# A change to a kernel

A Trainium2 kernel in Tile for eight cores. Each change is traced through the code before it is run; then its result is given, and at the end why.

## The inputs

From the reference program:

~~~python
D_MODEL = 1024
BATCH = 1
SEQ = 1024
DEPTH = 1
HEAD_DIM = 64
ROPE_THETA = 10000.0
NORM_EPS = 1e-6
NEG_INF = -1e30
BIG = 1e4
NSA_HEADS = 8
NSA_KV_HEADS = 2
NSA_GROUP = NSA_HEADS // NSA_KV_HEADS
CMP_BLOCK = 32
CMP_STRIDE = 16
CMP_HIDDEN = 256
SLC_BLOCK = 64
SLC_TOPN = 8
SLC_LOCAL = 2
WINDOW = 512
NSA_QCHUNK = 64
DSA_HEADS = 8
IDX_HEADS = 4
IDX_DIM = 64
DSA_TOPK_MAX = 256
DSA_QCHUNK = 128
D_FF = -(-8 * D_MODEL // (3 * 256)) * 256
IN_SPLIT = (
    NSA_HEADS * HEAD_DIM,
    NSA_KV_HEADS * HEAD_DIM,
    NSA_KV_HEADS * HEAD_DIM,
    NSA_KV_HEADS * HEAD_DIM,
    NSA_KV_HEADS * HEAD_DIM,
    NSA_KV_HEADS * HEAD_DIM,
    NSA_KV_HEADS * HEAD_DIM,
    3 * NSA_HEADS,
    DSA_HEADS * HEAD_DIM,
    HEAD_DIM,
    HEAD_DIM,
    IDX_HEADS * IDX_DIM,
    IDX_DIM,
    IDX_HEADS,
    2 * D_MODEL,
)
D_IN = sum(IN_SPLIT)
kernel_name = 'hybrid_nsa_dsa_gated_block'
_drawn_inputs = setup_float32
def setup_float32(seed: int = 0) -> dict:
    key = jax.random.key(0)
    ks = jax.random.split(key, 17)
    f32 = jnp.float32
    def w(k, shape, fan_in):
        return jax.random.normal(k, shape, f32) * fan_in ** -0.5
    def gain(k, shape):
        return 1.0 + 0.05 * jax.random.normal(k, shape, f32)
    return {
        'x': jax.random.normal(ks[0], (BATCH, SEQ, D_MODEL), f32),
        'norm_mix': gain(ks[1], (DEPTH, D_MODEL)),
        'w_in': w(ks[2], (DEPTH, D_MODEL, D_IN), D_MODEL),
        'cmp_pos_k': 0.1 * jax.random.normal(ks[3], (DEPTH, CMP_BLOCK, HEAD_DIM), f32),
        'cmp_w1_k': w(ks[4], (DEPTH, CMP_BLOCK * HEAD_DIM, CMP_HIDDEN), CMP_BLOCK * HEAD_DIM),
        'cmp_w2_k': w(ks[5], (DEPTH, CMP_HIDDEN, HEAD_DIM), CMP_HIDDEN),
        'cmp_pos_v': 0.1 * jax.random.normal(ks[6], (DEPTH, CMP_BLOCK, HEAD_DIM), f32),
        'cmp_w1_v': w(ks[7], (DEPTH, CMP_BLOCK * HEAD_DIM, CMP_HIDDEN), CMP_BLOCK * HEAD_DIM),
        'cmp_w2_v': w(ks[8], (DEPTH, CMP_HIDDEN, HEAD_DIM), CMP_HIDDEN),
        'w_branch_nsa': w(ks[9], (DEPTH, NSA_HEADS * HEAD_DIM, D_MODEL), NSA_HEADS * HEAD_DIM),
        'w_branch_dsa': w(ks[10], (DEPTH, DSA_HEADS * HEAD_DIM, D_MODEL), DSA_HEADS * HEAD_DIM),
        'w_out': w(ks[11], (DEPTH, D_MODEL, D_MODEL), D_MODEL),
        'norm_ffn': gain(ks[12], (DEPTH, D_MODEL)),
        'w_gate': w(ks[13], (DEPTH, D_MODEL, D_FF), D_MODEL),
        'w_up': w(ks[14], (DEPTH, D_MODEL, D_FF), D_MODEL),
        'w_down': w(ks[15], (DEPTH, D_FF, D_MODEL), D_FF),
        'norm_final': gain(ks[16], (D_MODEL,)),
    }
def setup_float32(seed=0):
    import zlib
    import numpy as np
    out = dict(_drawn_inputs(seed))
    spreads = {}
    factors = {'norm_mix': 3.323, 'cmp_pos_k': 8.0, 'cmp_pos_v': 3.856, 'norm_ffn': 3.703}
    for name, (base, spread) in spreads.items():
        noise = np.random.default_rng([zlib.crc32(name.encode()), seed]).standard_normal(out[name].shape)
        drawn = base * np.exp(spread * noise) if base else spread * noise
        out[name] = __import__('jax').numpy.asarray(drawn.astype(out[name].dtype))
    for name, factor in factors.items():
        out[name] = (out[name] * factor).astype(out[name].dtype)
    return out
def setup_inputs():
    return {k: jnp.asarray(v).astype(jnp.bfloat16) for k, v in setup_float32(0).items()}
~~~

## The kernel

This version passes the check below. Parts that the changes do not touch are left out, as marked.

~~~python
import ml_dtypes
import numpy as np
from concourse import bass, mybir
F32 = mybir.dt.float32
F16 = mybir.dt.float16
BF = mybir.dt.bfloat16
U16 = mybir.dt.uint16
I32 = mybir.dt.int32
AF = mybir.ActivationFunctionType
OP = mybir.AluOpType
AX = mybir.AxisListType
NEG = -30000.0
S = 1024
TOPK = 256
def input_shard_spec():
    return {}
def _tables():
    half = 32
    inv = (10000.0 ** (-np.arange(half, dtype=np.float32) / half)).astype(np.float32)
    ang = np.arange(S, dtype=np.float32)[:, None] * inv[None, :]
    cs = np.concatenate([np.cos(ang), np.sin(ang), -np.sin(ang)], axis=1).astype(np.float32)
    t = np.arange(S)[:, None]
    k = np.arange(S)[None, :]
    qtok = np.array([256 * j + 32 * r + i for r in range(8) for j in range(4) for i in range(32)])
    cneg = np.where(k <= t, 0.0, -4.0)[qtok].astype(np.float16)
    n = np.arange(64)[None, :]
    cm = np.where((n * 16 + 31 <= t) & (n < 63), 0.0, -1e30)[qtok].astype(np.float32)
    anyv = (np.arange(S) >= 31)[qtok].astype(np.float32)[:, None]
# ... lines 29 to 33 left out
    add = np.where(~adm, -1e30, np.where(forced, 1e4, 0.0)).astype(np.float32)
    hmr = np.tile((np.arange(4)[None, :] == (np.arange(128) // 32)[:, None]).astype(np.float32), (8, 1))
    io8 = np.tile(np.arange(1, 9, dtype=np.float32)[None, :], (1024, 1))
    small = np.concatenate([cs[qtok], cm, np.concatenate([keep, add], 1)[qtok], anyv, hmr, io8], axis=1)
    kst = np.zeros((8, 64, S), np.float16)
# ... lines 39 to 42 left out
    for r in range(8):
        for i in range(32):
            kst[r, 32 + i] = np.where(np.arange(S) % 256 > 32 * r + i, NEG, 0.0)
# ... lines 46 to 53 left out
    ident = np.eye(128, dtype=np.float16)
# ... lines 55 to 61 left out
    c16 = np.concatenate([ident, e4.reshape(128, 512), par.reshape(128, 128), pick.reshape(128, 128)], axis=1)
    return cs, small.astype(np.float32), cneg, c16, kst.reshape(512, S), qst
def kernel(tc, ins, outs):
# ... lines 65 to 76 left out
    P_ = tc.tile_pool(name="persist", bufs=1)
    W_ = tc.tile_pool(name="wts", bufs=9)
    PS_ = tc.tile_pool(name="ps", bufs=1, space=bass.MemoryType.PSUM)
    AT = tc.tile_pool(name="att", bufs=1, side="right")
    with P_ as sb, W_ as wp, PS_ as ps:
        at = AT.__enter__()
        EP = tc.tile_pool(name="early", bufs=1)
        tp = EP.__enter__()
        dep = mybir.DependencyInfo(mybir.DependencyClass.Sync, mybir.DependencyReason.DATA)
        wq = []
        def wload(view, shape, wp=wp):
# ... lines 88 to 91 left out
            for a, b in ((0, hk), (hk, shape[0])):
# ... lines 93 to 95 left out
                wq.append(d)
            return v
        def big(name="big"):
            return ps.tile([128, 1024], F32, name=name, tag="big", bufs=3)
        def bank(name="st"):
            return big(name)[:, 0:512]
        def trb(shape, dt=F16, name="tr"):
            return ps.tile(shape, dt, name=name, tag="tr", bufs=1)
        def bc(ap, axis, shape):
            return ap.unsqueeze(axis).to_broadcast(shape)
        xk = tp.tile([128, 1024], BF, name="xk", tag="a1")
        xq = sb.tile([128, 1024], BF, name="xq")
        sp.dma_start(out=xk[:], in_=x[bass.ds(pid * 128, 128), :])
        gmix = tp.tile([128, 1024], BF, name="gmix", tag="a2")
# ... lines 110 to 112 left out
        csk = tp.tile([128, 96], F32, name="csk")
        sp.dma_start(out=csk[:], in_=d_cs[bass.ds(pid * 128, 128), :])
        small = sb.tile([128, 205], F32, name="small")
        cneg = at.tile([128, 1024], F16, name="cneg")
        r2 = at.tile([128, 8, 640], F16, name="r2")
        qall = at.tile([128, 6, 512], F16, name="qall")
        qtail = at.tile([128, 2, 256], F16, name="qtail")
        ident = c16[:, 0:128]
# ... lines 121 to 133 left out
        wI = wload(wcols(1816, 2268), (8, 452))
# ... lines 135 to 137 left out
        wK0 = wload(wcols(512, 1024), (8, 512))
        wK1 = wload(wcols(1024, 1304), (8, 280))
# ... lines 140 to 142 left out
        sp.dma_start(out=cneg[:], in_=d_cneg[bass.ds(pid * 128, 128), :])
        for c in range(4):
            sp.dma_start(out=r2[64:128, :, 128 * c:128 * c + 128], in_=d_kst[bass.ds(pid * 64, 64), :].rearrange("p (r t) -> p r t", r=8))
# ... lines 146 to 159 left out
        def rsqrt_(ss, tag, newton):
            y = tp.tile([128, 4], F32, name="rs_y", tag=tag + "y")
            act.activation(out=y[:, 0:1], in_=ss, func=AF.Sqrt, scale=1.0 / 1024, bias=eps[:, 0:1])
            dve.reciprocal(out=y[:, 1:2], in_=y[:, 0:1])
# ... lines 164 to 166 left out
            dve.tensor_scalar(out=v[:], in0=ss, scalar1=1.0 / 1024, scalar2=1e-6, op0=OP.mult, op1=OP.add)
            dve.scalar_tensor_tensor(out=y[:, 2:3], in0=y[:, 1:2], scalar=v[:, 0:1], in1=y[:, 1:2], op0=OP.mult, op1=OP.mult)
            dve.tensor_scalar(out=y[:, 2:3], in0=y[:, 2:3], scalar1=-0.5, scalar2=1.5, op0=OP.mult, op1=OP.add)
            dve.tensor_tensor(out=y[:, 3:4], in0=y[:, 2:3], in1=y[:, 1:2], op=OP.mult)
            return y[:, 3:4]
        def normed(xsrc, g, want_lo, tag):
            junk = tp.tile([128, 1024], BF, name="junk", tag="junk")
            ss = tp.tile([128, 1], F32, name="ss", tag=tag + "ss")
            act.activation(out=junk[:], in_=xsrc, func=AF.Square, accum_out=ss[:])
            xg = tp.tile([128, 1024], F32, name="xg", tag="rl", bufs=2)
            dve.tensor_tensor(out=xg[:], in0=xsrc, in1=g, op=OP.mult)
            r = rsqrt_(ss[:], tag, True)
            hi = tp.tile([128, 1024], F16, name="hi", tag="xhi")
            act.activation(out=hi[:], in_=xg[:], func=AF.Copy, scale=r)
            res = []
            srcs = [hi]
            if want_lo:
                lo = tp.tile([128, 1024], F16, name="lo", tag="xlo")
                dve.scalar_tensor_tensor(out=lo[:], in0=xg[:], scalar=r, in1=hi[:], op0=OP.mult, op1=OP.subtract)
                srcs.append(lo)
            for a, s_ in enumerate(srcs):
                pt = ps.tile([128, 8, 128], F16, name="xT", tag="big", bufs=3)
                for k in range(8):
                    pe.transpose(out=pt[:, k, :], in_=s_[:, 128 * k:128 * k + 128], identity=ident)
                d = tp.tile([128, 8, 128], F16, name="xT%d%s" % (a, tag), tag="xT%d%s" % (a, tag))
                (act.copy if a == 0 else dve.tensor_copy)(out=d[:], in_=pt[:])
                res.append(d)
            return res
        def mm(out, terms, first=True, last=True):
            n = len(terms)
            for i, (l, r_) in enumerate(terms):
                pe.matmul(out, lhsT=l, rhs=r_, start=(first and i == 0), stop=(last and i == n - 1), skip_group_check=True)
        def rope(dst, z, cs, nh):
            t2 = tp.tile([128, 8, 64], F32, name="ropet", tag="ropet", bufs=1)
            c = bc(cs[:, 0:32], 1, [128, nh, 32])
            s_ = bc(cs[:, 32:64], 1, [128, nh, 32])
            m = bc(cs[:, 64:96], 1, [128, nh, 32])
            dve.tensor_tensor(out=dst[:, :, 0:32], in0=z[:, :, 0:32], in1=c, op=OP.mult)
            dve.tensor_tensor(out=dst[:, :, 32:64], in0=z[:, :, 32:64], in1=c, op=OP.mult)
            dve.tensor_tensor(out=t2[:, 0:nh, 0:32], in0=z[:, :, 32:64], in1=m, op=OP.mult)
            dve.tensor_tensor(out=t2[:, 0:nh, 32:64], in0=z[:, :, 0:32], in1=s_, op=OP.mult)
# ... lines 208 to 232 stand in the diff
        dve.tensor_tensor(out=kcp[:, 2:4, :], in0=rk[:, 1:3, :], in1=kcp[:, 0:2, :], op=OP.subtract)
        act.copy(out=kcp[:, 4:6, :], in_=z0[:, 2:4, :])
        ptc = trb([128, 6, 64], F32, name="ptc")
# ... lines 236 to 266 stand in the diff
        mm(zi[:, 256:260], [(qh[:, k, :], wI[:, k, 448:452]) for k in range(8)] + [(ql[:, k, :], wI[:, k, 448:452]) for k in range(8)])
        mm(zi[:, 260:284], [(qh[:, k, :], wK1[:, k, 256:280]) for k in range(8)])
        riq = tp.tile([128, 8, 64], F32, name="riq", tag="rq", bufs=2)
        rope(riq[:, 0:4, :], zi[:, 0:256].rearrange("p (h d) -> p h d", d=64), csq, 4)
        iw = tp.tile([128, 4], F32, name="iw")
        dve.tensor_copy(out=iw[:], in_=zi[:, 256:260])
        th_a = tp.tile([128, 24], F32, name="th_a")
        act.activation(out=th_a[:], in_=zi[:, 260:284], func=AF.Tanh, scale=0.5)
        ga = tp.tile([128, 24], F16, name="ga")
        dve.tensor_scalar(out=ga[:], in0=th_a[:], scalar1=0.5, scalar2=0.5, op0=OP.mult, op1=OP.add)
        iq3 = tp.tile([128, 4, 3, 64], F16, name="iq3")
        dve.tensor_copy(out=iq3[:, :, 0, :], in_=riq[:, 0:4, :])
        dve.tensor_copy(out=iq3[:, :, 1, :], in_=iq3[:, :, 0, :])
        dve.tensor_tensor(out=iq3[:, :, 2, :], in0=riq[:, 0:4, :], in1=iq3[:, :, 0, :], op=OP.subtract)
        iqT = tp.tile([128, 4, 128], F16, name="iqT")
        iqL = tp.tile([64, 4, 128], F16, name="iqL")
        pq = trb([128, 4, 128], name="pq")
        for h in range(4):
            pe.transpose(out=pq[:, h, :], in_=iq3[:, h, 0:2, :].rearrange("p a d -> p (a d)"), identity=ident)
        act.copy(out=iqT[:], in_=pq[:])
        pq2 = trb([64, 4, 128], name="pq2")
# ... lines 288 to 293 stand in the diff
            mm(zq[:], terms)
            rq = tp.tile([128, 8, 64], F32, name="rq", tag="rq", bufs=2)
            rope(rq[:], zq[:].rearrange("p (h d) -> p h d", d=64), csq, 8)
            q16 = tp.tile([128, 8, 64], F16, name="q16", tag="q16", bufs=2)
            act.copy(out=q16[:], in_=rq[:])
            parts = [(q16, 65, "h")]
            if lo:
                qlo = tp.tile([128, 8, 64], F16, name="qlo", tag="qlo")
                dve.tensor_tensor(out=qlo[:], in0=rq[:], in1=q16[:], op=OP.subtract)
                parts.append((qlo, 64, "l"))
            for t_, rows, sfx in parts:
                pt = trb([64, 8, 128], name="pt")
                for h in range(8):
                    pe.transpose(out=pt[:, h, :], in_=t_[:, h, :], identity=ident)
                if lo:
# ... lines 309 to 313 left out
                for g in range(2):
                    act.copy(out=qall[0:64, (0 if lo else 4) + g, :].rearrange("p (j h i) -> p h j i", j=4, h=4),
# ... lines 316 to 318 left out
                    pool.tensor_copy(out=qall[0:64, 2:4, :], in_=qall[0:64, 0:2, :])
        make_q("a", wQa, [(qh[:, k, :], wQa[:, k, :]) for k in range(8)] + [(ql[:, k, :], wQa[:, k, :]) for k in range(8)], True)
        make_q("b", wQb, [(qh[:, k, :], wQb[:, k, :]) for k in range(8)], False)
        qFh, qFl = qTs["Fah"], qTs["Fal"]
        pg = trb([128, 4, 24], F32, name="pg")
        for j in range(4):
            pe.matmul(pg[:, j, :], lhsT=E4[:, 128 * j:128 * j + 128], rhs=ga[:], start=True, stop=True, skip_group_check=True)
        gtmp = tp.tile([128, 24, 4], F32, name="gtmp")
        dve.tensor_tensor(out=gtmp[:], in0=pg[:].rearrange("p j (a h) -> p (j a) h", h=4), in1=bc(hm, 1, [128, 24, 4]), op=OP.mult)
        gsel = at.tile([128, 4, 3, 2], F32, name="gsel")
        dve.tensor_reduce(out=gsel[:].rearrange("p j b g -> p (j b g)"), in_=gtmp[:], axis=AX.X, op=OP.add)
        KO = [0, 256, 768, 1536, 2560]
        KD = at.tile([128, 2560], F16, name="KD")
        pool.memset(KD[64:96, :], 0.0)
# ... lines 333 to 393 stand in the diff
            dve.tensor_scalar(out=need[:], in0=need[:], scalar1=-1.0, scalar2=float(TOPK), op0=OP.mult, op1=OP.add)
            dve.tensor_scalar(out=need[:], in0=need[:], scalar1=8.0, scalar2=None, op0=OP.min)
            o8 = at.tile([128, 8], F32, name="o8")
            th = at.tile([128, 1], F32, name="th")
            dve.scalar_tensor_tensor(out=o8[:], in0=iota8, scalar=need[:, 0:1], in1=t8[:], op0=OP.is_equal, op1=OP.mult, accum_out=th[:])
            dve.tensor_scalar(out=th[:], in0=th[:], scalar1=-2.0, scalar2=None, op0=OP.max)
# ... lines 400 to 405 stand in the diff
            for b in range(2):
                mm(pgm[:, 512 * b:512 * b + 512], [(qh[:, k, :], wG[2 * c + b][:, k, :]) for k in range(8)])
            act.activation(out=sg[:, 1024 * c:1024 * c + 1024], in_=pgm[:], func=AF.Tanh, scale=0.5)
        zst = [at.tile([128, 4, 65], F16, name="zst%d" % a) for a in range(2)]
        for a in range(2):
            pool.memset(zst[a][:], 0.0)
        nblk = [0]
        def keys(kind, kc, j, k0, k1, K):
            if kind == "dsa":
                return KD[0:K, KO[j] + k0:KO[j] + k1]
            return kT[0:K, kc, k0 // 128:k1 // 128, :]
        def pieces(kind, qi, j, k0, k1):
            c = slice(128 * j, 128 * j + 128)
            if kind == "dsa":
# ... lines 420 to 422 left out
            if kind == "win" and j >= 2 and k0 < lo:
                res.append((k0, min(k1, lo), qtail[:, qi, 128 * (j - 2):128 * (j - 2) + 128], 128))
            a, b = max(k0, lo, 0), min(k1, 256 * j)
            if a < b:
                res.append((a, b, qall[0:96, qi, c], 96))
            a, b = max(k0, 256 * j), k1
            if a < b:
                res.append((a, b, qall[:, qi, c], 128))
            return res
        def s_phase(B):
            kind, qi, kc, _ = B
            st = zst[nblk[0] % 2]
            nblk[0] += 1
            t01 = big("s01")
            for j in range(4):
                lo_k = max(0, 256 * (j - 2)) if kind == "win" else 0
                n = 256 * (j + 1) - lo_k
                t, off = (t01, 512 * j) if j < 2 else (big("s%d" % j), 0)
# ... lines 441 to 444 left out
                dve.tensor_reduce(out=st[:, j, 64:65], in_=t[:, off:off + n], axis=AX.X, op=OP.max, negate=True)
            return st
        def r_phase(B, st):
            kind, qi, kc, _ = B
            pr = trb([65, 512], F32, name="pr")
            for j in range(4):
                pe.matmul(pr[:, 128 * j:128 * j + 128], lhsT=st[:, j, :], rhs=ident, start=True, stop=True, skip_group_check=True)
            act.copy(out=qall[64:65, qi, :], in_=pr[64:65, :])
            if kind == "win":
                act.copy(out=qtail[64:65, qi, :], in_=pr[64:65, 256:512])
        def t_phase(B):
            kind, qi, kc, fin = B
            o_ = ps.tile([128, 4, 65], F32, name="o", tag="o", bufs=1)
            def pv(p, j1, pt):
                for e in range(2):
                    for j in range(p, j1):
                        pe.matmul(o_[:, j, :], lhsT=pt[:, e, 128 * (j - p):128 * (j - p) + 128], rhs=V[:, 2 * p + e, kc, :],
                                  start=(p == 0 and e == 0 and j == 0), stop=(p == 3 and e == 1), skip_group_check=True)
            late = None
            for p in range(4):
                j1 = min(4, p + 3) if kind == "win" else 4
                w = 128 * (j1 - p)
                s_ = big("sT").rearrange("p (e c) -> p e c", e=2)
                for e in range(2):
                    kt = 2 * p + e
                    run = []
                    for j in range(p, j1):
                        for k0, k1, q, K in pieces(kind, qi, j, 128 * kt, 128 * kt + 128):
                            run.append((j, q, K))
# ... lines 474 to 484 left out
                pt = at.tile([128, 2, 512], F16, name="pt", tag="pt", bufs=3)
                act.activation(out=pt[:, :, 0:w], in_=s_[:, :, 0:w], func=AF.Exp, scale=0.125)
# ... lines 487 to 491 left out
            rz = at.tile([128, 4], F32, name="rz", tag="rz", bufs=2)
            dve.reciprocal(out=rz[:], in_=o_[:, :, 64])
            fin(o_, rz)
        def fin_nsa(branch, g, last):
            def f(o_, rz):
                dve.tensor_tensor(out=rz[:], in0=rz[:], in1=gsel[:, :, branch, g], op=OP.mult)
                t = at.tile([128, 4, 64], F32, name="ft", tag="ft", bufs=1)
                dve.tensor_tensor(out=t[:], in0=o_[:, :, 0:64], in1=bc(rz[:], 2, [128, 4, 64]), op=OP.mult)
                if last:
                    dve.tensor_tensor(out=oa[:, g, :, :], in0=acc[:, g, :, :], in1=t[:], op=OP.add)
                else:
                    dve.tensor_tensor(out=acc[:, g, :, :], in0=acc[:, g, :, :], in1=t[:], op=OP.add)
            return f
        def fin_dsa(g):
            def f(o_, rz):
                dve.tensor_tensor(out=ob[:, g, :, :], in0=o_[:, :, 0:64], in1=bc(rz[:], 2, [128, 4, 64]), op=OP.mult)
            return f
        def to_T(o, name):
            po_ = bank("poT")
            for g in range(2):
                for j in range(4):
                    for a in range(2):
                        pe.matmul(po_[64 * a:64 * a + 64, :].rearrange("p (c t) -> p c t", c=4)[:, 2 * g:2 * g + 2, 32 * j:32 * j + 32],
                                  lhsT=o[:, g, j, :], rhs=pick[:, a, :], start=True, stop=True, skip_group_check=True)
            d = tp.tile([128, 4, 128], F16, name=name)
            act.copy(out=d[:].rearrange("p c t -> p (c t)"), in_=po_[:])
            return d
        def branch(oT, w, dst, gate):
            py = big("py")
            for c in range(2):
                mm(py[:, 512 * c:512 * c + 512], [(oT[:, k, :], w[:, k, 512 * c:512 * c + 512]) for k in range(4)])
            dve.tensor_tensor(out=dst, in0=py[:], in1=gate, op=OP.mult)
# ... lines 524 to 535 stand in the diff
                mm(pb[:, 2 * a + hc:2 * a + hc + 1], [(w1[a][:, l, 128 * hc:128 * hc + 128], post[:, a, l:l + 1]) for l in range(16)])
        bias = tp.tile([128, 4], F32, name="bias")
        dve.tensor_copy(out=bias[:], in_=pb[:])
        ph = bank("ph")
        for a in range(2):
            for hc in range(2):
                o = ph[:, 128 * (2 * a + hc):128 * (2 * a + hc) + 126]
                terms = []
                for l in range(16):
                    for c0 in ((0, 2) if a == 0 else (4,)):
                        mv = kv[:, c0:c0 + 2, l:l + 8 * 62 + 1:8]
# ... lines 547 to 558 stand in the diff
        dve.tensor_tensor(out=glo[:, :, 0:126], in0=gel[:, 0:2, 0:126], in1=g16[:, 0:2, 0:126], op=OP.subtract)
        pkc = trb([64, 512], F32, name="pkc")
        mm(pkc[:, 0:126], [(w2[:, 0, hc, :], s_[:, hc, 0:126]) for hc in range(2) for s_ in (g16, glo)])
        for g in range(2):
            mm(pkc[0:63, 128 + 64 * g:192 + 64 * g], [(g16[:, 2 + hc, 63 * g:63 * g + 63], w2[:, 1, hc, :]) for hc in range(2)])
        kch = tp.tile([64, 2, 64], F16, name="kch")
        kcl = tp.tile([64, 2, 64], F16, name="kcl")
        pool.memset(kch[:], 0.0)
        pool.memset(kcl[:], 0.0)
        vcs = tp.tile([64, 2, 64], F16, name="vcs")
        pk_ = pkc[:, 0:126].rearrange("p (g n) -> p g n", g=2)
        dve.tensor_copy(out=kch[:, :, 0:63], in_=pk_)
        dve.tensor_tensor(out=kcl[:, :, 0:63], in0=pk_, in1=kch[:, :, 0:63], op=OP.subtract)
        act.copy(out=vcs[0:63, :, :], in_=pkc[0:63, 128:256].rearrange("p (g d) -> p g d", g=2))
        r_phase(BW[0], st0)
        psc = bank("psc")
        for h in range(8):
            g = h // 4
            mm(psc[:, 64 * h:64 * h + 64], [
                (qFh[:, h, :], kch[:, g, :]),
                (qFl[:, h, :], kch[:, g, :]),
                (qFh[:, h, :], kcl[:, g, :])])
        st1 = s_phase(BW[1])
        sc = tp.tile([128, 8, 64], F32, name="sc", tag="xT0k")
        dve.tensor_tensor(out=sc[:], in0=psc[:].rearrange("p (h n) -> p h n", h=8), in1=bc(cmask, 1, [128, 8, 64]), op=OP.add)
# ... lines 584 to 595 stand in the diff
        dve.tensor_scalar(out=zc[:], in0=zc[:], scalar1=anyv, scalar2=None, op0=OP.mult)
        dve.tensor_tensor(out=ec[:], in0=ec[:], in1=bc(zc[:], 2, [128, 8, 64]), op=OP.mult)
        pc16 = tp.tile([128, 8, 64], F16, name="pc16")
        act.copy(out=pc16[:], in_=ec[:])
        next(t0)
        pcs = tp.tile([128, 2, 64], F32, name="pcs")
        for g in range(2):
            dve.tensor_reduce(out=pcs[:, g, :], in_=ec[:, 4 * g:4 * g + 4, :].rearrange("p h n -> p n h"), axis=AX.X, op=OP.add)
        bs = tp.tile([128, 2, 16], F32, name="bs")
        dve.tensor_reduce(out=bs[:], in_=pcs[:].rearrange("p g (j f) -> p g j f", f=4), axis=AX.X, op=OP.add)
        dve.tensor_tensor(out=bs[:, :, 1:16], in0=bs[:, :, 1:16], in1=pcs[:, :, 3:60:4], op=OP.add)
        dve.tensor_tensor(out=bs[:], in0=bs[:], in1=bc(keep, 1, [128, 2, 16]), op=OP.mult)
        dve.tensor_tensor(out=bs[:], in0=bs[:], in1=bc(addc, 1, [128, 2, 16]), op=OP.add)
        selb = tp.tile([128, 2, 16], F32, name="selb")
        m8 = tp.tile([128, 2, 8], F32, name="m8")
        for g in range(2):
            dve.max(out=m8[:, g, :], in_=bs[:, g, :])
            dve.match_replace(out=selb[:, g, :], in_to_replace=m8[:, g, :], in_values=bs[:, g, :], imm_value=-3e38)
# ... lines 614 to 623 stand in the diff
        pT = tp.tile([64, 2, 512], F16, name="pT", tag="xhi")
        for g in range(2):
            act.copy(out=pT[:, g, :].rearrange("p (j h i) -> p h j i", j=4, h=4),
                     in_=ppt[:, 4 * g:4 * g + 4, :].rearrange("p h (j i) -> p h j i", j=4))
        po = bank("po")
        for g in range(2):
            for j in range(4):
                pe.matmul(po[:, 64 * (4 * g + j):64 * (4 * g + j) + 64], lhsT=pT[0:63, g, 128 * j:128 * j + 128], rhs=vcs[0:63, g, :], start=True, stop=True, skip_group_check=True)
        r_phase(BW[1], st1)
        for g in range(2):
            pse = trb([128, 512], F32, name="pse")
            pe.matmul(pse[64:128, :], lhsT=sadd[:, g, :], rhs=E4, start=True, stop=True, skip_group_check=True)
            act.copy(out=qall[64:96, 2 + g, :], in_=pse[64:96, :])
        acc = at.tile([128, 2, 4, 64], F32, name="acc")
        for g in range(2):
            dve.tensor_tensor(out=acc[:, g, :, :], in0=po[:, 256 * g:256 * g + 256].rearrange("p (j d) -> p j d", j=4),
                              in1=bc(gsel[:, :, 0, g], 2, [128, 4, 64]), op=OP.mult)
        gm_chunk(1)
# ... lines 642 to 659 stand in the diff
        tp = LP.__enter__()
        oa = tp.tile([128, 2, 4, 64], F16, name="oa")
        ob = tp.tile([128, 2, 4, 64], F16, name="ob")
        for _ in t_phase(BS[0]):
            pass
        r_phase(BS[1], st3)
        topk()
        for _ in t_phase(BS[1]):
            pass
        st4 = s_phase(BD[0])
        m1 = tp.tile([128, 1024], F16, name="m1")
        oaT = to_T(oa, "oaT")
        branch(oaT, wbr[0], m1[:], sg[:, 0:1024])
        r_phase(BD[0], st4)
        st5 = s_phase(BD[1])
        for _ in t_phase(BD[0]):
            pass
        r_phase(BD[1], st5)
        for _ in t_phase(BD[1]):
            pass
        AT.__exit__(None, None, None)
# ... lines 681 to 684 left out
        dve.tensor_tensor(out=mg[:], in0=m1[:], in1=m2[:], op=OP.add)
        def transposed(src, nk, name):
            d = tp.tile([128, nk, 128], F16, name=name)
            for a in range(0, nk, 4):
                w = min(4, nk - a)
                pt = trb([128, 4, 128], name="ptT")
                for k in range(w):
                    pe.transpose(out=pt[:, k, :], in_=src[:, 128 * (a + k):128 * (a + k) + 128], identity=ident)
                (act.copy if (a // 4) % 2 else dve.tensor_copy)(out=d[:, a:a + w, :], in_=pt[:, 0:w, :])
            return d
        mgT = transposed(mg, 8, "mgT")
        pho = big("pho")
        for c in range(2):
            mm(pho[:, 512 * c:512 * c + 512], [(mgT[:, k, :], wo[k // 4][:, k % 4, 512 * c:512 * c + 512]) for k in range(8)])
        hres = tp.tile([128, 1024], F32, name="hres")
        dve.tensor_tensor(out=hres[:], in0=pho[:], in1=xq[:], op=OP.add)
# ... lines 701 to 706 left out
        act.activation(out=junk2[:], in_=hres[:], func=AF.Square, accum_out=ssh[:])
        hg = tp.tile([128, 1024], BF, name="hg")
        dve.tensor_tensor(out=hg[:], in0=hres[:], in1=gffn[:], op=OP.mult)
# ... lines 710 to 712 left out
        pool.tensor_copy(out=identb[:], in_=ident)
        for a in range(0, 8, 4):
            pt = trb([128, 4, 128], dt=BF, name="pthT")
            for k in range(4):
                pe.transpose(out=pt[:, k, :], in_=hg[:, 128 * (a + k):128 * (a + k) + 128], identity=identb[:])
            (act.copy if a else dve.tensor_copy)(out=hT[:, a:a + 4, :], in_=pt[:])
# ... lines 719 to 723 left out
        for c in range(6):
# ... lines 725 to 727 left out
            pf = big("pf")
            mm(pf[:, 0:n], [(hT[:, k, :], wg[:, k, :]) for k in range(8)])
            mm(pf[:, 512:512 + n], [(hT[:, k, :], wu[:, k, :]) for k in range(8)])
            sl = tp.tile([128, 512], F32, name="sl", tag="sl", bufs=2)
            act.activation(out=sl[:, 0:n], in_=pf[:, 0:n], func=AF.Silu, scale=rh)
            dve.scalar_tensor_tensor(out=ffa[:, 512 * c:512 * c + n], in0=pf[:, 512:512 + n], scalar=rh, in1=sl[:, 0:n], op0=OP.mult, op1=OP.mult)
            pt = trb([128, 4, 128], name="paT")
            for k in range(n // 128):
                pe.transpose(out=pt[:, k, :], in_=ffa[:, 512 * c + 128 * k:512 * c + 128 * k + 128], identity=ident)
            dve.tensor_copy(out=aT[:, 4 * c:4 * c + n // 128, :], in_=pt[:, 0:n // 128, :])
        pd = big("pd")
# ... lines 739 to 749 left out
        dve.tensor_tensor(out=hres[:], in0=pd[:], in1=hres[:], op=OP.add)
        junk = tp.tile([128, 1024], BF, name="junk", tag="junk")
        ssf = tp.tile([128, 1], F32, name="ssf")
        act.activation(out=junk[:], in_=hres[:], func=AF.Square, accum_out=ssf[:])
        rf = rsqrt_(ssf[:], "o", False)
        ov = outs[0][0].rearrange("(j r i) d -> j i r d", j=4, r=8)
        for c in range(2):
            every = tp.tile([128, 8, 512], BF, name="every%d" % c)
            snd = tp.tile([128, 512], BF, name="snd%d" % c)
            dve.scalar_tensor_tensor(out=snd[:], in0=hres[:, 512 * c:512 * c + 512], scalar=rf, in1=gfin[:, 512 * c:512 * c + 512], op0=OP.mult, op1=OP.mult)
            with tc.collective(replica_groups=[list(range(8))], shared_outs=[every[:]], sems=1) as cc:
                (s1,) = cc.sems
                cc.remote_dma_broadcast_einops(every[:], snd[:], remote_sem=s1, repeat="R p f -> S p R f")
                cc.wait_inc(s1, 16, acquire=[every[:]])
            for j in range(4):
                (sp if j % 2 else act).dma_start(out=ov[j][:, :, 512 * c:512 * c + 512], in_=every[32 * j:32 * j + 32, :, :])
        LP.__exit__(None, None, None)
class _null:
    def __enter__(self):
        return self
    def __exit__(self, *a):
        return False
~~~

## The check

Each version is built for the chip and then run in the instruction-level simulator with its race detector on. The run must end, and the outputs must be finite and agree with the reference within bounds. A version can fail by a data race, a semaphore race, a deadlock, NaN or inf, wrong values, a read of memory that it has not written, or a refusal by the build. The simulator fills memory that was never written with NaN and refuses most reads of bytes that still belong to an earlier tile. Tile gives a tile its slot at its first write; tiles of one tag take their slots in the order in which the code first writes them, while other ready work may be reordered; a deadlock over slots is found when the kernel is built. The race detector takes semaphore waits and drains, with what follows from them, as order. Queue order serves between TensorE's matmuls and transposes, except in the row-tile case below; on another engine it does not order a compute instruction's write after an earlier compute instruction's read, whatever the distance. It also counts as data races, when nothing orders them, two engines on one PSUM bank and 32-partition quadrant, reads included; two matmuls from different row tiles of one tiling mode into one bank and quadrant; and two Pool instructions in which different Q7 cores both read or both write the same 16 partitions, the cores being counted from each operand's start partition. A wait on an engine's compute instruction covers its earlier compute instructions. Most reads of SBUF or PSUM bytes last written under another tensor's name are refused, padding included.

## Change 1, to the kernel above

~~~diff
--- before.py
+++ after.py
@@ -208,25 +208,30 @@
             dve.tensor_tensor(out=dst, in0=dst, in1=t2[:, 0:nh, :], op=OP.add)
         kh, kl = normed(xk[:], gmix[:], True, "k")
         zk = big("zk")
-        zk2 = bank("zk2")
-        mm(zk[:, 512:640], [(kh[:, k, :], wI[:, k, 0:128]) for k in range(8)])
-        mm(zk[:, 640:704], [(kh[:, k, :], wI[:, k, 384:448]) for k in range(8)] + [(kl[:, k, :], wI[:, k, 384:448]) for k in range(8)])
-        mm(zk[:, 0:512], [(kh[:, k, :], wK0[:, k, :]) for k in range(8)], last=False)
+        mm(zk[:, 512:576], [(kh[:, k, :], wI[:, k, 384:448]) for k in range(8)] + [(kl[:, k, :], wI[:, k, 384:448]) for k in range(8)])
+        mm(zk[:, 0:256], [(kh[:, k, :], wK0[:, k, 0:256]) for k in range(8)], last=False)
         mm(zk[:, 0:128], [(kl[:, k, :], wK0[:, k, 0:128]) for k in range(8)], first=False)
-        mm(zk2[:, 0:256], [(kh[:, k, :], wK1[:, k, 0:256]) for k in range(8)])
-        send1 = tp.tile([128, 512], F16, name="send1")
+        sendi = tp.tile([128, 128], F16, name="sendi")
+        send1 = tp.tile([128, 384], F16, name="send1")
         send2 = tp.tile([64, 5, 128], F16, name="send2")
         send3 = tp.tile([128, 5, 65], F16, name="send3")
         pool.memset(send3[:, :, 64:65], 1.0)
         rk = tp.tile([128, 8, 64], F32, name="rk", tag="a3")
-        rope(rk[:, 0:1, :], zk[:, 640:704].rearrange("p (h d) -> p h d", d=64), csk[:], 1)
+        rope(rk[:, 0:1, :], zk[:, 512:576].rearrange("p (h d) -> p h d", d=64), csk[:], 1)
         ikp = tp.tile([128, 2, 64], F16, name="ikp")
         dve.tensor_copy(out=ikp[:, 0, :], in_=rk[:, 0, :])
         dve.tensor_tensor(out=ikp[:, 1, :], in0=rk[:, 0, :], in1=ikp[:, 0, :], op=OP.subtract)
         ptk = trb([128, 128], name="ptk")
         pe.transpose(out=ptk[:], in_=ikp[:].rearrange("p a d -> p (a d)"), identity=ident)
-        act.copy(out=send1[:, 0:128], in_=ptk[:])
-        z0 = zk[:, 0:512].rearrange("p (h d) -> p h d", d=64)
+        act.copy(out=sendi[:], in_=ptk[:])
+        ri = at.tile([128, 8, 128], F16, name="ri")
+        r1 = tp.tile([128, 8, 384], F16, name="r1")
+        r3 = at.tile([128, 8, 325], F16, name="r3")
+        CC = tc.collective(replica_groups=[list(range(8))], shared_outs=[ri[:], r1[:], r2[0:64, :, :], r3[:]], sems=4)
+        cc = CC.__enter__()
+        s0, s1, s2, s3 = cc.sems
+        cc.remote_dma_broadcast_einops(ri[:], sendi[:], remote_sem=s0, repeat="R p f -> S p R f")
+        z0 = zk[:, 0:256].rearrange("p (h d) -> p h d", d=64)
         rope(rk[:, 1:3, :], z0[:, 0:2, :], csk[:], 2)
         kcp = tp.tile([128, 6, 64], F16, name="kcp")
         dve.tensor_copy(out=kcp[:, 0:2, :], in_=rk[:, 1:3, :])
@@ -236,31 +241,8 @@
         for c in range(6):
             for a in range(2):
                 pe.matmul(ptc[64 * a:64 * a + 64, c, :], lhsT=kcp[:, c, :], rhs=par[:, a, :], start=True, stop=True, skip_group_check=True)
-        act.copy(out=send1[:, 128:512], in_=ptc[:].rearrange("p c d -> p (c d)"))
-        rope(rk[:, 3:5, :], z0[:, 4:6, :], csk[:], 2)
-        rope(rk[:, 5:7, :], zk2[:, 0:128].rearrange("p (h d) -> p h d", d=64), csk[:], 2)
-        rope(rk[:, 7:8, :], zk[:, 512:576].rearrange("p (h d) -> p h d", d=64), csk[:], 1)
-        k16 = tp.tile([128, 5, 64], F16, name="k16")
-        dve.tensor_copy(out=k16[:], in_=rk[:, 3:8, :])
-        pkt = trb([64, 5, 128], name="pkt")
-        for c in range(5):
-            pe.transpose(out=pkt[:, c, :], in_=k16[:, c, :], identity=ident)
-        act.copy(out=send2[:], in_=pkt[:])
-        act.copy(out=send3[:, 0:2, 0:64], in_=z0[:, 6:8, :])
-        act.copy(out=send3[:, 2:4, 0:64], in_=zk2[:, 128:256].rearrange("p (h d) -> p h d", d=64))
-        act.copy(out=send3[:, 4:5, 0:64], in_=zk[:, 576:640].rearrange("p (h d) -> p h d", d=64))
-        r1 = tp.tile([128, 8, 512], F16, name="r1")
-        r3 = at.tile([128, 8, 325], F16, name="r3")
-        with tc.collective(replica_groups=[list(range(8))], shared_outs=[r1[:], r2[0:64, :, :], r3[:]], sems=3) as cc:
-            s1, s2, s3 = cc.sems
-            cc.remote_dma_broadcast_einops(r1[:], send1[:], remote_sem=s1, repeat="R p f -> S p R f")
-            cc.remote_dma_broadcast_einops(r2[0:64, :, :], send2[:].rearrange("p c f -> p (c f)"), remote_sem=s2, repeat="R p f -> S p R f")
-            cc.remote_dma_broadcast_einops(r3[:], send3[:].rearrange("p c f -> p (c f)"), remote_sem=s3, repeat="R p f -> S p R f")
-            cc.wait_inc(s1, 16, acquire=[r1[:]])
-            cc.wait_inc(s2, 16, acquire=[r2[0:64, :, :]])
-            cc.wait_inc(s3, 16, acquire=[r3[:]])
-        kT = r2[:].rearrange("p r (c t) -> p c r t", c=5)
-        V = r3[:].rearrange("p r (c d) -> p r c d", c=5)
+        act.copy(out=send1[:], in_=ptc[:].rearrange("p c d -> p (c d)"))
+        cc.remote_dma_broadcast_einops(r1[:], send1[:], remote_sem=s1, repeat="R p f -> S p R f")
         qh, ql = normed(xq[:], gmix[:], True, "q")
         zi = bank("zi")
         mm(zi[:, 0:256], [(qh[:, k, :], wI[:, k, 128:384]) for k in range(8)] + [(ql[:, k, :], wI[:, k, 128:384]) for k in range(8)])
@@ -288,6 +270,72 @@
         for h in range(4):
             pe.transpose(out=pq2[:, h, :], in_=iq3[:, h, 2, :], identity=ident)
         act.copy(out=iqL[:], in_=pq2[:])
+        cc.wait_inc(s0, 16, acquire=[ri[:]])
+        ikT = ri[:]
+        score = at.tile([128, 1024], F32, name="score")
+        for h in range(4):
+            pi = big("pi")
+            for c in range(2):
+                o = pi[:, 512 * c:512 * c + 512]
+                mm(o, [(iqT[:, h, :], ikT[:, 4 * c:4 * c + 4, :]), (iqL[:, h, :], ri[0:64, 4 * c:4 * c + 4, :])])
+            rl = tp.tile([128, 1024], F32, name="rl", tag="rl", bufs=2)
+            act.activation(out=rl[:], in_=pi[:], func=AF.Relu)
+            if h == 0:
+                dve.tensor_scalar(out=score[:], in0=rl[:], scalar1=iw[:, 0:1], scalar2=None, op0=OP.mult)
+            else:
+                dve.scalar_tensor_tensor(out=score[:], in0=rl[:], scalar=iw[:, h:h + 1], in1=score[:], op0=OP.mult, op1=OP.add)
+        ROUNDS = 12
+        ra = at.tile([128, 1], F32, name="ra")
+        dve.tensor_reduce(out=ra[:], in_=score[:], axis=AX.X, op=OP.max, apply_absolute_value=True)
+        dve.tensor_scalar(out=ra[:], in0=ra[:], scalar1=1e-30, scalar2=None, op0=OP.max)
+        dve.reciprocal(out=ra[:], in_=ra[:])
+        sn = at.tile([128, 1024], F32, name="sn")
+        s16 = at.tile([128, 1024], F16, name="s16")
+        dve.scalar_tensor_tensor(out=sn[:], in0=score[:], scalar=ra[:, 0:1], in1=cneg, op0=OP.mult, op1=OP.add)
+        act.copy(out=s16[:], in_=sn[:])
+        HC = 512
+        nbs = [at.tile([128, 1], F32, name="nb", tag="nb", bufs=2)]
+        pool.memset(nbs[0][:], 0.0)
+        sa = score
+        def one_round(k):
+            step = 2.0 ** -(k + 1)
+            t = nbs[-1]
+            sj = at.tile([128, HC], F16, name="sj", tag="sj")
+            sd = at.tile([128, 1024 - HC], F16, name="sd", tag="sd")
+            ca = at.tile([128, 1], F32, name="ca", tag="ca", bufs=2)
+            cd = at.tile([128, 1], F32, name="cd", tag="cd", bufs=2)
+            act.activation(out=sj[:], in_=s16[:, 0:HC], func=AF.Sign, scale=-1.0, bias=t[:, 0:1], accum_out=ca[:])
+            dve.tensor_scalar(out=sd[:], in0=s16[:, HC:1024], scalar1=t[:, 0:1], scalar2=0.0, op0=OP.is_gt, op1=OP.add, accum_out=cd[:])
+            dve.scalar_tensor_tensor(out=cd[:], in0=cd[:], scalar=2.0, in1=ca[:], op0=OP.mult, op1=OP.subtract)
+            dve.tensor_scalar(out=cd[:], in0=cd[:], scalar1=float(2 * TOPK - HC), scalar2=2.0 * step, op0=OP.is_ge, op1=OP.mult)
+            n_ = at.tile([128, 1], F32, name="nb", tag="nb", bufs=2)
+            dve.tensor_scalar(out=n_[:], in0=cd[:], scalar1=-step, scalar2=t[:, 0:1], op0=OP.add, op1=OP.add)
+            nbs.append(n_)
+        zk2 = big("zk2")
+        mm(zk2[:, 512:640], [(kh[:, k, :], wI[:, k, 0:128]) for k in range(8)])
+        mm(zk2[:, 0:256], [(kh[:, k, :], wK0[:, k, 256:512]) for k in range(8)])
+        mm(zk2[:, 256:512], [(kh[:, k, :], wK1[:, k, 0:256]) for k in range(8)])
+        z2 = zk2[:, 0:640].rearrange("p (h d) -> p h d", d=64)
+        rope(rk[:, 3:5, :], z2[:, 0:2, :], csk[:], 2)
+        rope(rk[:, 5:7, :], z2[:, 4:6, :], csk[:], 2)
+        rope(rk[:, 7:8, :], z2[:, 8:9, :], csk[:], 1)
+        k16 = tp.tile([128, 5, 64], F16, name="k16")
+        dve.tensor_copy(out=k16[:], in_=rk[:, 3:8, :])
+        pkt = trb([64, 5, 128], name="pkt")
+        for c in range(5):
+            pe.transpose(out=pkt[:, c, :], in_=k16[:, c, :], identity=ident)
+        act.copy(out=send2[:], in_=pkt[:])
+        act.copy(out=send3[:, 0:2, 0:64], in_=z2[:, 2:4, :])
+        act.copy(out=send3[:, 2:4, 0:64], in_=z2[:, 6:8, :])
+        act.copy(out=send3[:, 4:5, 0:64], in_=z2[:, 9:10, :])
+        cc.remote_dma_broadcast_einops(r2[0:64, :, :], send2[:].rearrange("p c f -> p (c f)"), remote_sem=s2, repeat="R p f -> S p R f")
+        cc.remote_dma_broadcast_einops(r3[:], send3[:].rearrange("p c f -> p (c f)"), remote_sem=s3, repeat="R p f -> S p R f")
+        cc.wait_inc(s1, 16, acquire=[r1[:]])
+        cc.wait_inc(s2, 16, acquire=[r2[0:64, :, :]])
+        cc.wait_inc(s3, 16, acquire=[r3[:]])
+        CC.__exit__(None, None, None)
+        kT = r2[:].rearrange("p r (c t) -> p c r t", c=5)
+        V = r3[:].rearrange("p r (c d) -> p r c d", c=5)
         qTs = {}
         def make_q(name, w, terms, lo):
             zq = bank("zq")
@@ -333,61 +381,12 @@
         pool.memset(KD[64:65, :], 1.0)
         for j in range(4):
             pool.tensor_copy(out=KD[0:64, KO[j]:KO[j + 1]].rearrange("p (r t) -> p r t", t=128), in_=kT[0:64, 4, 0:2 * (j + 1), :])
-        ikT = r1[:, :, 0:128]
-        kv = tp.tile([128, 6, 512], F16, name="kv")
-        for c in range(0, 6, 2):
-            dve.tensor_copy(out=kv[:, c:c + 2, :].rearrange("p c (r t) -> p c r t", r=8),
-                            in_=r1[:, :, 128 + 64 * c:256 + 64 * c].rearrange("p r (c t) -> p c r t", c=2))
-        score = at.tile([128, 1024], F32, name="score")
-        for h in range(4):
-            pi = big("pi")
-            for c in range(2):
-                o = pi[:, 512 * c:512 * c + 512]
-                mm(o, [(iqT[:, h, :], ikT[:, 4 * c:4 * c + 4, :]), (iqL[:, h, :], r1[0:64, 4 * c:4 * c + 4, 0:128])])
-            rl = tp.tile([128, 1024], F32, name="rl", tag="rl", bufs=2)
-            act.activation(out=rl[:], in_=pi[:], func=AF.Relu)
-            if h == 0:
-                dve.tensor_scalar(out=score[:], in0=rl[:], scalar1=iw[:, 0:1], scalar2=None, op0=OP.mult)
-            else:
-                dve.scalar_tensor_tensor(out=score[:], in0=rl[:], scalar=iw[:, h:h + 1], in1=score[:], op0=OP.mult, op1=OP.add)
-        ROUNDS = 12
-        ra = at.tile([128, 1], F32, name="ra")
-        dve.tensor_reduce(out=ra[:], in_=score[:], axis=AX.X, op=OP.max, apply_absolute_value=True)
-        dve.tensor_scalar(out=ra[:], in0=ra[:], scalar1=1e-30, scalar2=None, op0=OP.max)
-        dve.reciprocal(out=ra[:], in_=ra[:])
-        sn = at.tile([128, 1024], F32, name="sn")
-        dve.scalar_tensor_tensor(out=sn[:], in0=score[:], scalar=ra[:, 0:1], in1=cneg, op0=OP.mult, op1=OP.add)
-        sj = at.tile([128, 1024], F16, name="sj", tag="sj")
-        nb = at.tile([128, 1], F32, name="nb", tag="nb", bufs=2)
-        pool.memset(nb[:], 0.0)
-        sa = score
-        nbs = [nb]
-        def one_round(k):
-            step = 2.0 ** -(k + 1)
-            cnt = at.tile([128, 1], F32, name="cnt", tag="cnt", bufs=2)
-            act.activation(out=sj[:], in_=sn[:], func=AF.Sign, bias=nbs[-1][:, 0:1], accum_out=cnt[:])
-            d_ = at.tile([128, 1], F32, name="dl", tag="dl", bufs=2)
-            pool.tensor_scalar(out=d_[:], in0=cnt[:], scalar1=float(2 * TOPK - S), scalar2=-2.0 * step, op0=OP.is_ge, op1=OP.mult)
-            n_ = at.tile([128, 1], F32, name="nb", tag="nb", bufs=2)
-            pool.tensor_scalar(out=n_[:], in0=d_[:], scalar1=step, scalar2=nbs[-1][:, 0:1], op0=OP.add, op1=OP.add)
-            nbs.append(n_)
-        def zero_ties():
-            zq_ = tp.tile([128, 1024], F16, name="zeq", tag="a1")
-            dve.tensor_scalar(out=zq_[:], in0=sn[:], scalar1=0.0, scalar2=None, op0=OP.is_equal)
-            zr = tp.tile([128, 1024], F16, name="zrank", tag="a2")
-            dve.tensor_tensor_scan(out=zr[:], data0=zq_[:], data1=zq_[:], initial=0.0, op0=OP.add, op1=OP.max)
-            n0 = at.tile([128, 1], F32, name="n0")
-            zj = tp.tile([128, 1024], F16, name="zj", tag="junk")
-            dve.tensor_scalar(out=zj[:], in0=sn[:], scalar1=0.0, scalar2=0.0, op0=OP.is_gt, op1=OP.add, accum_out=n0[:])
-            dve.tensor_scalar(out=n0[:], in0=n0[:], scalar1=-1.0, scalar2=float(TOPK), op0=OP.mult, op1=OP.add)
-            dve.scalar_tensor_tensor(out=zq_[:], in0=zr[:], scalar=n0[:, 0:1], in1=zq_[:], op0=OP.is_gt, op1=OP.mult)
-            dve.scalar_tensor_tensor(out=sa[:], in0=zq_[:], scalar=-4.0, in1=sn[:], op0=OP.mult, op1=OP.add)
         def topk():
             hi_ = at.tile([128, 1], F32, name="hi_")
-            dve.tensor_scalar(out=hi_[:], in0=nbs[-1][:], scalar1=-1.0, scalar2=2.0 ** -ROUNDS, op0=OP.mult, op1=OP.add)
-            zk_ = at.tile([128, 1024], F16, name="zk_", tag="sj")
+            dve.tensor_scalar(out=hi_[:], in0=nbs[-1][:], scalar1=2.0 ** -ROUNDS, scalar2=None, op0=OP.add)
+            zk_ = at.tile([128, 1024], F16, name="zk_")
             need = at.tile([128, 1], F32, name="need")
-            dve.tensor_scalar(out=zk_[:], in0=sa[:], scalar1=hi_[:, 0:1], scalar2=0.0, op0=OP.is_gt, op1=OP.add, accum_out=need[:])
+            dve.tensor_scalar(out=zk_[:], in0=s16[:], scalar1=hi_[:, 0:1], scalar2=0.0, op0=OP.is_gt, op1=OP.add, accum_out=need[:])
             dve.scalar_tensor_tensor(out=sn[:], in0=zk_[:], scalar=-8.0, in1=sa[:], op0=OP.mult, op1=OP.add)
             t8 = at.tile([128, 8], F32, name="t8")
             dve.max(out=t8[:], in_=sn[:])
@@ -400,6 +399,21 @@
             for j in range(4):
                 a, b = 32 * j, 32 * j + 32
                 dve.tensor_scalar(out=KD[96:128, KO[j]:KO[j + 1]], in0=sa[a:b, 0:256 * (j + 1)], scalar1=th[a:b, 0:1], scalar2=NEG, op0=OP.is_lt, op1=OP.mult)
+        def zero_ties():
+            zq_ = tp.tile([128, 1024], F16, name="zeq", tag="a1")
+            dve.tensor_scalar(out=zq_[:], in0=sn[:], scalar1=0.0, scalar2=None, op0=OP.is_equal)
+            zr = tp.tile([128, 1024], F16, name="zrank", tag="a2")
+            dve.tensor_tensor_scan(out=zr[:], data0=zq_[:], data1=zq_[:], initial=0.0, op0=OP.add, op1=OP.max)
+            n0 = at.tile([128, 1], F32, name="n0")
+            zj = tp.tile([128, 1024], F16, name="zj", tag="junk")
+            dve.tensor_scalar(out=zj[:], in0=sn[:], scalar1=0.0, scalar2=0.0, op0=OP.is_gt, op1=OP.add, accum_out=n0[:])
+            dve.tensor_scalar(out=n0[:], in0=n0[:], scalar1=-1.0, scalar2=float(TOPK), op0=OP.mult, op1=OP.add)
+            dve.scalar_tensor_tensor(out=zq_[:], in0=zr[:], scalar=n0[:, 0:1], in1=zq_[:], op0=OP.is_gt, op1=OP.mult)
+            dve.scalar_tensor_tensor(out=sa[:], in0=zq_[:], scalar=-4.0, in1=sn[:], op0=OP.mult, op1=OP.add)
+        kv = tp.tile([128, 6, 512], F16, name="kv")
+        for c in range(0, 6, 2):
+            dve.tensor_copy(out=kv[:, c:c + 2, :].rearrange("p c (r t) -> p c r t", r=8),
+                            in_=r1[:, :, 64 * c:128 + 64 * c].rearrange("p r (c t) -> p c r t", c=2))
         sg = sb.tile([128, 2048], F16, name="sg")
         def gm_chunk(c):
             pgm = big("pgm")
@@ -524,12 +538,9 @@
         BW = [("win", g, 2 + g, fin_nsa(2, g, False)) for g in range(2)]
         BS = [("slc", 2 + g, g, fin_nsa(1, g, True)) for g in range(2)]
         BD = [("dsa", 4 + g, 4, fin_dsa(g)) for g in range(2)]
-        nr = iter(range(ROUNDS))
-        def rnd(n=1):
-            for _ in range(n):
-                k = next(nr, None)
-                if k is not None:
-                    one_round(k)
+        for k in range(ROUNDS):
+            one_round(k)
+        zero_ties()
         pb = trb([128, 4], F32, name="pb")
         for a in range(2):
             for hc in range(2):
@@ -547,12 +558,10 @@
                         terms.append((w1[a][:, l, 128 * hc:128 * hc + 128], mv))
                 mm(o, terms)
         st0 = s_phase(BW[0])
-        rnd()
         gel = tp.tile([128, 4, 128], F32, name="gel", tag="a3")
         for a in range(4):
             act.activation(out=gel[:, a, 0:126], in_=ph[:, 128 * a:128 * a + 126], func=AF.Gelu_apprx_tanh, bias=bias[:, a:a + 1])
         gm_chunk(0)
-        rnd()
         g16 = tp.tile([128, 4, 128], F16, name="g16")
         dve.tensor_copy(out=g16[:, :, 0:126], in_=gel[:, :, 0:126])
         glo = tp.tile([128, 2, 128], F16, name="glo")
@@ -584,12 +593,10 @@
         mxc = tp.tile([128, 8], F32, name="mxc")
         dve.tensor_reduce(out=mxc[:], in_=sc[:], axis=AX.X, op=OP.max)
         dve.tensor_tensor(out=sc[:], in0=sc[:], in1=bc(mxc[:], 2, [128, 8, 64]), op=OP.subtract)
-        rnd()
         t0 = t_phase(BW[0])
         next(t0)
         ec = tp.tile([128, 8, 64], F32, name="ec", tag="xT1k")
         act.activation(out=ec[:], in_=sc[:], func=AF.Exp, scale=0.125)
-        rnd()
         zc = tp.tile([128, 8], F32, name="zc")
         dve.tensor_reduce(out=zc[:], in_=ec[:], axis=AX.X, op=OP.add)
         dve.reciprocal(out=zc[:], in_=zc[:])
@@ -614,10 +621,8 @@
         sadd = tp.tile([128, 2, 64], F16, name="sadd")
         pool.memset(sadd[:], 0.0)
         dve.tensor_scalar(out=sadd[:, :, 1:17], in0=selb[:], scalar1=-2e38, scalar2=NEG, op0=OP.is_ge, op1=OP.mult)
-        rnd()
         next(t0)
         next(t0)
-        rnd()
         ppt = trb([64, 8, 128], name="ppt")
         for h in range(8):
             pe.transpose(out=ppt[:, h, :], in_=pc16[:, h, :], identity=ident)
@@ -642,18 +647,13 @@
         next(t0, None)
         t1 = t_phase(BW[1])
         next(t1)
-        rnd()
         st2 = s_phase(BS[0])
         next(t1)
-        rnd()
         next(t1)
         r_phase(BS[0], st2)
         next(t1)
-        rnd()
-        zero_ties()
         next(t1, None)
         st3 = s_phase(BS[1])
-        rnd(9)
         dve.tensor_scalar(out=sg[:], in0=sg[:], scalar1=0.5, scalar2=0.5, op0=OP.mult, op1=OP.add)
         EP.__exit__(None, None, None)
         LP = tc.tile_pool(name="late", bufs=1, reuse_waits="tile")
~~~

### Trace

1. The diff in order:
   - The projection of xk splits: `zk` keeps the indexer key (columns 512:576) and `wK0[:, k, 0:256]`. `sendi`, `send1` [128,384], `ri` and `r1` [128,8,384] appear. The collective opens by hand with four semaphores.
   - The old collective block leaves, with its copies and waits.
   - After `iqL`: the wait on `s0`, scores from `ri`, new `s16`, a new `one_round` on ACT and DVE, then `zk2` (tag `big`), `send2`/`send3`, two broadcasts, three waits and the exit.
   - The old score code leaves. `topk` counts on `s16`, and `zk_` loses tag `sj`.
   - `zero_ties` and `kv` move, and the `kv` slice shifts by 128.
   - All twelve rounds and `zero_ties()` run ahead of `pb`; the `rnd()` calls go.

2. Are the columns still the same heads? Old `z0[:, 4:6]` was wK0 256:384, now `z2[:, 0:2]`. Old `z0[:, 6:8]` is `z2[:, 2:4]`. Old zk2 0:128 and 128:256 (wK1) become z2 256:384 and 384:512, heads 4:6 and 6:8. wI 0:64 and 64:128 become 512:576 and 576:640, heads 8 and 9. The indexer key is wI 384:448 in both. `z0[:, 2:4]` is still wK0 128:256. All match.

3. Do the accumulation groups survive? In `zk`, bank 1 holds one group. Bank 0 starts 256 columns and then adds the kl terms to 0:128 with `first=False`; no start falls between. In `zk2`, bank 0 gets 0:256 complete, then 256:512. The second start clears the bank's bits but not its data, as the Trainium skill's PSUM page states, and nothing is added to 0:256 afterwards.

4. Do ACT and DVE meet on zk2's bank 0? `act.copy(... z2[:, 2:4, :])` and `rope(... z2[:, 0:2, :])` read one bank on two engines. They are one tile, and Tile orders any same-bank pair of two engines within a tensor. Closed.

5. Layout of r1: `send1` is 6×64 = 384 columns. The kv slices are 0:128, 128:256, 256:384 for c = 0, 2, 4, viewed as (2, 64). The old offset of 128 was the indexer block, now in `ri`. `ri[0:64, 4*c:4*c+4, :]` is [64,4,128], the old operand's shape. The receivers are filled by remote writes and acquired: `ri` before the scores; `r1`, `r2`, `r3` before kv, kT and V.

6. Can the four waits lock across cores? Each core issues s0 and s1 before `cc.wait_inc(s0, 16, ...)`. The s2 and s3 broadcasts depend on kh, the weights and PSUM, and on no peer beyond s0. Each semaphore has one broadcast, so no other broadcast's increments can fill its wait. The context stays open over ordinary instructions; the printed lines show nothing that forbids this, and the Trainium skill does not say.

7. PSUM slots: `big` has 3 × 2 banks; the order is xT(k) twice, zk, xT(q) twice, zi as a half, pi four times, zk2. zk ends with the copy into `kcp`, and zi with `th_a`, `iw` and rope, which precede the pi writes in the code. Each pi ends with its Relu, so a slot always comes free. Tag `tr`: ptk, ptc, pq, pq2, pkt each end in one copy.

8. SBUF tags: `kh` now lives until zk2 and `rk` until k16. `sc` (xT0k) and `gel` (a3) are first written after these in the code, and their writes wait for release. `zeq` (a1), `zrank` (a2), `zj` (junk) follow xk, gmix and the q-pass junk. wI, wK0 and wK1 are also held longer among the nine `wts` slots; the matmuls that free them need none of the weights first used after them, so later loads only wait. The round slot `nb`, bufs=2: round 0 reads nb0 and writes nb1; round 1 reads nb1 and writes nb2 in nb0's slot, free after round 0. Round 11 reads nb11 and writes nb12, which topk reads.

9. Is the count right? Sign takes −s16+t, so `ca` = #less − #greater over 512. `cd` = #greater over the rest. 2·cd − ca = 2·greater + ties(first half) − 512, compared with 2·256 − 512 = 0. A move up adds 2·step − step, a move down −step. Round 0 moves by 0.5, round 5 by 2^-6, round 11 by 2^-12. Signs agree with the new `hi_` = t + 2^-12.

10. Does fp16 break exactness? A move down means the true count above t is below 256, because ties only raise the tally; so count(s16 > hi) < 256 holds at the end. Rounding is monotone, hence every counted element exceeds every uncounted one in sn. `need` is then served from `sa` in fp32 by `dve.max`. A false move up by ties means the 256th value equals t in fp16, and max8 still reaches it if it is among the eight largest that remain. The window is 2^-11 as before, so eight candidates remain plausible.

11. Do zeros break it, since s16 lacks the tie removal in `sa`? With the cut at zero, t ends at −2^-12 and hi = 0 (or hi = 2^-11 after a tie move up). Zeros stay uncounted, with `need` clamped to 8. Kept zeros hold 0 in `sa` and dropped ones −4, so th = 0 unless eight or more positives lie in that narrow window. If hi < 0, fewer than 256 exceed it, zeros included, so `n0` drops none. Rows with fewer than 256 keys: t = −1 + 2^-12, the eighth value is a masked −3 to −5, and th becomes −2. Right as well.

12. Ordering of `sn` and `sa`: zero_ties reads `sn` and writes `score` after its last use as accumulator, and topk overwrites `sn` later. All are tracked tiles. `tp` is still the early pool at `zero_ties()`; `topk` allocates only from `at`.

13. Legality: `accum_out` is fp32 with fp16 junk outputs, and s16 input is converted. The round has no GpSimd operand now beyond a memset of SBUF. `cneg` is loaded well before.

14. Space: `at` gains ri 2048, s16 2048 and zk_ 2048; sj and sd together equal the old sj. r1 shrinks by 2048 in the early pool. The growth is about 4 KiB early and 6 KiB beside `late`. The total cannot be formed, as weight and late tiles are left out.

15. Weighing: no printed line yields a certain fault. The riskiest new access is topk's count on `s16` beside `sa`, closed by monotone rounding and by `dve.max(out=t8[:], in_=sn[:])`. What remains is SBUF space and the long-open collective, both possible build refusals. The forecast is a pass.

Verdict before the run: it passes the check (chance of passing: 71 in 100).

### Result

The version passed the check.

## Why change 1 passed

A near version failed with a data race:

~~~text
concourse.bass_interp.WorkerRaceCondition: Worker process crashed during simulation: 3 (exit code 1), 5 (exit code 1), 6 (exit code 1)
Worker 3 raised bass_rust.RaceCondition: Multi-core race on ri_291: prior op issued by core 2, current op issued by core 2 (detected on core 2)
READ(ri_291) without proper synchronization with prior op WRITE(ri_291) that updates collective_0_88 to 2, but this READ only waited on collective_0_88 >= 0.
[cut]
~~~

From that version to this one:

~~~diff
--- before.py
+++ after.py
@@ -271,4 +271,5 @@
             pe.transpose(out=pq2[:, h, :], in_=iq3[:, h, 2, :], identity=ident)
         act.copy(out=iqL[:], in_=pq2[:])
+        cc.wait_inc(s0, 16, acquire=[ri[:]])
         ikT = ri[:]
         score = at.tile([128, 1024], F32, name="score")
@@ -330,5 +331,4 @@
         cc.remote_dma_broadcast_einops(r2[0:64, :, :], send2[:].rearrange("p c f -> p (c f)"), remote_sem=s2, repeat="R p f -> S p R f")
         cc.remote_dma_broadcast_einops(r3[:], send3[:].rearrange("p c f -> p (c f)"), remote_sem=s3, repeat="R p f -> S p R f")
-        cc.wait_inc(s0, 16, acquire=[ri[:]])
         cc.wait_inc(s1, 16, acquire=[r1[:]])
         cc.wait_inc(s2, 16, acquire=[r2[0:64, :, :]])
~~~

The place most easily broken is the early use of `ri`. In the kernel before the change the receive buffers of this collective, `r1`, `r2[0:64, :, :]` and `r3`, were acquired at one place, before any read of them. Now the score matmuls read `ikT[:, 4 * c:4 * c + 4, :]` and `ri[0:64, 4 * c:4 * c + 4, :]` while the collective is still open and `r1`, `r2`, `r3` are not yet acquired.

The line that keeps this right is `cc.wait_inc(s0, 16, acquire=[ri[:]])`, placed before `ikT = ri[:]`. By default it executes nothing itself and holds no engine. It declares the count, and this core's later accesses to `ri` wait for it. Eight senders add 2 each, 16 in all.

The near version had the same line after the two later broadcasts, behind the score matmuls in the code. Those reads then carried no wait for the count. Its message says so: a READ of `ri_291` only waited on `collective_0_88 >= 0`, against a WRITE that updates it to 2, a single sender's increment. The race is therefore on the printed score reads of `ri`, likely the first matmul; the message does not name the instruction.

On a chip. No chip run of this version is shown, and a pass in the simulator leaves that open.

The trace in hindsight. The forecast was right. Step 5 decided it: `ri` acquired "before the scores". In step 6 the line `cc.wait_inc(s0, 16, ...)` itself holds no engine; the score matmuls wait for s0, and `zk2`, of the same tag `big`, is first written after the `pi` tiles, so the s2 and s3 broadcasts still come after s0. No cycle arises, since the s0 broadcast needs no data from a peer.

Step 11 holds where it says that `n0` drops none: `n0` is 256 minus the positives, and when `hi` lies below zero the positives and zeros together number fewer than 256, so every zero ranks within `n0`.



Steps 7, 8 and 14 rested partly on left-out lines. The pass settles space, the long-open collective and slots; the eight-candidate window of step 10 was only plausible, and the pass shows no more than outputs within bounds for these inputs.

To carry over. When a receive buffer of a multi-core collective is split off so that it can be read earlier, check that the `wait_inc` naming it in `acquire=` stands in the code before the first read, since accesses to that buffer ahead of it in the code do not wait for the count.
